# A change to a kernel

A Trainium2 kernel in Tile for eight cores. Each change is traced through the code before it is run; then its result is given, and at the end why.

## The inputs

From the reference program:

~~~python
D_MODEL = 2048
BATCH = 1
SEQ = 256
DEPTH = 1
FOX_HEADS = 8
FOX_HEAD_DIM = 128
FOX_WIDTH = FOX_HEADS * FOX_HEAD_DIM
NSA_HEADS = 8
NSA_KV_GROUPS = 2
NSA_HPG = NSA_HEADS // NSA_KV_GROUPS
NSA_QK_DIM = 192
NSA_V_DIM = 128
NSA_WIDTH = NSA_HEADS * NSA_V_DIM
CMP_BLOCK = 32
CMP_STRIDE = 16
CMP_HIDDEN = 256
SEL_BLOCK = 64
SEL_TOPK = 16
SEL_LOCAL = 2
FORCE_SCORE = 1.0e4
WINDOW = 512
Q_BLOCK = 128
SEL_Q_CHUNK = 32
KV_K = NSA_KV_GROUPS * NSA_QK_DIM
KV_V = NSA_KV_GROUPS * NSA_V_DIM
D_FF = -(-(8 * D_MODEL) // (3 * 256)) * 256
RMS_EPS = 1e-6
IN_SPLITS = (FOX_WIDTH, FOX_WIDTH, FOX_WIDTH, FOX_HEADS,
             NSA_HEADS * NSA_QK_DIM, KV_K, KV_V, KV_K, KV_V, KV_K, KV_V,
             3 * NSA_HEADS, D_MODEL, D_MODEL)
D_IN = sum(IN_SPLITS)
kernel_name = "hybrid_fox_nsa_gated_parallel_block"
~~~

The reference program's inputs, by name, type and shape, before any split over the cores:

~~~text
x: bfloat16 [1, 256, 2048]
norm_attn: bfloat16 [1, 2048]
w_in: bfloat16 [1, 2048, 10656]
fox_f_bias: bfloat16 [1, 8]
fox_q_gain: bfloat16 [1, 128]
fox_k_gain: bfloat16 [1, 128]
nsa_q_gain: bfloat16 [1, 192]
nsa_kc_gain: bfloat16 [1, 192]
nsa_ks_gain: bfloat16 [1, 192]
nsa_kw_gain: bfloat16 [1, 192]
cmp_pe_k: bfloat16 [1, 32, 192]
cmp_w1_k: bfloat16 [1, 6144, 256]
cmp_w2_k: bfloat16 [1, 256, 192]
cmp_pe_v: bfloat16 [1, 32, 128]
cmp_w1_v: bfloat16 [1, 4096, 256]
cmp_w2_v: bfloat16 [1, 256, 128]
w_up_fox: bfloat16 [1, 1024, 2048]
w_up_nsa: bfloat16 [1, 1024, 2048]
w_out: bfloat16 [1, 2048, 2048]
norm_ffn: bfloat16 [1, 2048]
w_ffn_gate: bfloat16 [1, 2048, 5632]
w_ffn_up: bfloat16 [1, 2048, 5632]
w_ffn_down: bfloat16 [1, 5632, 2048]
~~~

## The kernel

This version passes the check below. Parts that the changes do not touch are left out, as marked.

~~~python
import ml_dtypes
import numpy as np
from concourse import bass, mybir
BF = mybir.dt.bfloat16
F32 = mybir.dt.float32
F16 = mybir.dt.float16
ALU = mybir.AluOpType
ACT = mybir.ActivationFunctionType
AX = mybir.AxisListType
GROUPS = [list(range(8))]
ALL = ("core_a", "core_b", "hbm")
NEG = -1.0e30
EPS = 1e-6
C_ID, C_U, C_FM, C_N0, C_N1, C_CB, C_W = 0, 128, 384, 512, 640, 896, 928
def input_shard_spec():
    return {
        "cmp_w1_k": (None, ALL, None),
        "cmp_w1_v": (None, ALL, None),
        "cmp_pe_k": (None, ALL, None),
        "cmp_pe_v": (None, ALL, None),
        "w_up_fox": (None, None, ALL),
        "w_up_nsa": (None, None, ALL),
# ... lines 23 to 28 left out
def _constants():
# ... lines 30 to 38 left out
    for h in range(8):
# ... lines 40 to 43 left out
        for t in range(2):
# ... lines 45 to 47 left out
            c[h, :, C_CB + t * 16 + 15] = NEG * 1.0e-5
    return c.astype(ml_dtypes.bfloat16)
def kernel(tc, ins, outs):
    nc = tc.nc
    V, S, G, PE = nc.vector, nc.scalar, nc.gpsimd, nc.tensor
    pid_sp, pid_s, pid_g = nc.sync.partition_id(), S.partition_id(), G.partition_id()
    const_d = nc.inline_tensor(_constants(), name="blk_consts")
    w_in = ins["w_in"][0].rearrange("(k p) c -> p k c", p=128)
# ... lines 56 to 58 left out
    SYNC = mybir.DependencyInfo(mybir.DependencyClass.Sync, mybir.DependencyReason.DATA)
    def load(dst, src, depth=3, after=None):
        i = nc.sync.dma_start(out=dst, in_=src)
        if len(loads) >= depth:
            tc.add_manual_dep(i.ins, loads[-depth].ins.name, SYNC, reason="load pacing")
        if after is not None:
            tc.add_manual_dep(i.ins, after.ins.name, SYNC, reason="exchange first")
        loads.append(i)
        return i
    with (
        tc.sbuf_pool(name="wts", bufs=1) as wp,
        tc.sbuf_pool(name="sb", bufs=1) as sb,
        tc.sbuf_pool(name="tmp", bufs=2) as tp,
        tc.psum_pool(name="pt", bufs=2) as pt,
        tc.psum_pool(name="pm", bufs=6) as pm,
        tc.manual_schedule(),
    ):
        rx1 = sb.tile([128, 12288], BF, name="rx1")
        kvall = sb.tile([128, 2, 8, 243], F16, name="kvall")
        parts = rx1[:, 4096:6144].bitcast(F32).rearrange("p (r c) -> p r c", r=8)
        oall = rx1[:, 8192:12288].rearrange("p (t r m q) -> p t r m q", t=2, r=8, m=2)
        hall = rx1[:, :].rearrange("p (i r t) -> p i r t", i=6, r=8)
        rx2 = sb.tile([128, 4096], BF, name="rx2")
        mall = rx2[:, :].rearrange("p (t r m q) -> p t r m q", t=2, r=8, m=2)
        yall = rx2[:, :].rearrange("p (t r c) -> p t r c", t=2, r=8)
        xall = sb.tile([128, 2, 8, 2, 128], BF, name="xall")
        ssall = sb.tile([8, 256], F32, name="ssall")
        ar = [wp.tile([128, n], BF, name=f"ar{i}") for i, n in enumerate([8192, 8192, 8192])]
# ... lines 87 to 89 left out
        w_q0 = wp.tile([128, 8, 256], BF, name="w_vm")
# ... lines 91 to 93 left out
        w1v = ar[2][:, 4096:5120].rearrange("p (j c) -> p j c", j=4)
        w2k = ar[2][:, 5120:5504].rearrange("p (m c) -> p m c", m=2)
        w2v = ar[2][:, 5504:5760].rearrange("p (m c) -> p m c", m=2)
        sg_t = sb.tile([128, 1040], F32, name="sg")
        sg = sg_t[:, 0:1024].rearrange("p (m c t) -> p m c t", m=2, c=2)
        fxs = sg_t[:].bitcast(F16).rearrange("p (r q) -> p r q", r=8)
        fxr = rx1[:, 0:2080].bitcast(F16).rearrange("p (r q) -> p r q", r=8)
        wd_t = [wp.tile([128, 8, 256], BF, name=f"wd{i}") for i in range(6)]
        w_up = wd_t[4:6]
        idt = sb.tile([128, 128], BF, name="idt")
        S.dma_start(out=idt[:], in_=const_d[0, :, C_ID:C_ID + 128])
        graw = sb.tile([16, 128], BF, name="graw")
        S.dma_start(out=graw[:], in_=ins["norm_attn"][0].rearrange("(k p) -> k p", p=128))
# ... lines 107 to 109 left out
        for h in range(2):
            load(w_kv[:, 8 * h:8 * h + 8, :], w_in[:, 8 * h:8 * h + 8, bass.ds(4616 + pid_sp * 243, 256)])
        cst = sb.tile([128, C_W], BF, name="cst")
        S.dma_start(out=cst[:], in_=const_d[bass.ds(pid_s, 1), :, :].rearrange("o p c -> (o p) c"))
        grow = sb.tile([24, 128], BF, name="grow")
        G.memset(grow[:], 0.0)
        for nme, r0 in [("fox_q_gain", 0), ("fox_k_gain", 1)]:
            G.dma_start(out=grow[r0:r0 + 1, :], in_=ins[nme][:, :])
        perow = sb.tile([16, 128], BF, name="perow")
        G.memset(perow[:], 0.0)
        G.dma_start(out=perow[0:8, 0:96], in_=ins["cmp_pe_k"][0].rearrange("j (h d) -> (j h) d", h=2))
        G.dma_start(out=perow[8:12, :], in_=ins["cmp_pe_v"][0])
        for n, nme in enumerate(["nsa_q_gain", "nsa_kc_gain", "nsa_ks_gain", "nsa_kw_gain"]):
            G.dma_start(out=grow[2 + 2 * n:4 + 2 * n, 0:96], in_=ins[nme][0].rearrange("(h d) -> h d", h=2))
        G.dma_start(out=grow[10:12, :], in_=ins["norm_ffn"][0].rearrange("(h d) -> h d", h=2))
        fb = sb.tile([128, 8], BF, name="fb")
        G.dma_start(out=fb[:], in_=ins["fox_f_bias"][0].partition_broadcast(128))
        def load_wg(m, after=None):
            for h in range(2):
                load(wd_t[2 * m + h][:], w_in[:, 8 * h:8 * h + 8, bass.ds(6560 + m * 2048 + pid_sp * 256, 256)], after=after if h == 0 else None)
        for h in range(2):
            load(w_f[:, 8 * h:8 * h + 8, :], w_in[:, 8 * h:8 * h + 8, bass.ds(pid_sp * 384, 392)])
        load(w_q[0], w_in[:, 0:8, bass.ds(3080 + pid_sp * 192, 256)])
        ident = idt[:]
        G.memset(fxs, 0.0)
        ones_b = cst[:, C_U + 128:C_U + 256]
        warm = sb.tile([128, 512], BF, name="warm")
        V.memset(warm[:], 0.0)
        ones_f = sb.tile([128, 128], F32, name="ones_f")
        V.memset(ones_f[:], 1.0)
        epsT = sb.tile([128, 1], F32, name="epsT")
        V.memset(epsT[:], EPS)
        id16 = sb.tile([128, 128], F16, name="id16")
        V.tensor_copy(id16[:], ident)
        def rsqrt(out, ssq, n):
            l = tp.tile(list(out.shape), F32, name="rs_l")
            S.activation(l[:], ssq, ACT.Ln, scale=1.0 / n, bias=epsT[0:out.shape[0], :])
            S.activation(out, l[:], ACT.Exp, scale=-0.5)
        wps = pm.tile([128, 512], F32, name="mps")
        def keep_warm(n):
            for _ in range(n):
                PE.matmul(wps[:], warm[:, 0:128], warm[:], start=True, stop=True)
        keep_warm(14)
        r = sb.tile([128, 2], F32, name="r")
        gT = sb.tile([128, 16], F32, name="gT")
        xh = wp.tile([128, 2, 2048], F16, name="w_o")
        xT = sb.tile([128, 16, 256], F16, name="xT")
        xjunk = xT[:, 0:4, :].rearrange("p k t -> p (k t)")
        sa = [sb.tile([128, 1], F32, name=f"sa{t}") for t in range(2)]
        sv = [sb.tile([128, 1], F32, name=f"sv{t}") for t in range(2)]
# ... lines 160 to 170 left out
        pid_v = V.partition_id()
        gps = pt.tile([128, 16], BF, name="tps")
        PE.transpose(gps[:], graw[:], ident[0:16, 0:16])
        V.tensor_copy(gT[:], gps[:])
        psk = [pm.tile([128, 512], F32, name="mps") for _ in range(2)]
        xps = [(pm if kk < 3 else pt).tile([128, 4, 256], F16, name="mps" if kk < 3 else "tps") for kk in range(4)]
# ... lines 177 to 194 left out
        ) as cc:
            sems = list(cc.sems)
            def bcast(dst, src, pattern, acquire, **kw):
                s = sems.pop(0)
                kw = kw or {"repeat": pattern}
                inc = cc.remote_dma_broadcast_einops(dst, src, remote_sem=s, **kw)
                cc.wait_inc(s, inc, acquire=acquire)
            kv_sb = sb.tile([128, 2, 243], F16, name="kv_sb")
# ... lines 203 to 213 left out
            def gate_part(m, c, hf):
                if c == 0 and hf == 0:
                    gate_ps[m] = pm.tile([128, 2, 256], F32, name="mps")
                for k in range(8 * hf, 8 * hf + 8):
                    PE.matmul(gate_ps[m][:, c, :], wd_t[2 * m + k // 8][:, k % 8, c * 128:(c + 1) * 128], xT[:, k, :], start=k == 0, stop=k == 15)
            def gate_finish(m):
                zz = tp.tile([128, 2, 256], F32, name="f2", bufs=3)
                S.activation(zz[:], gate_ps[m][:], ACT.Exp, scale=-1.0)
                S.activation(zz[:], zz[:], ACT.Ln, bias=1.0)
                S.activation(sg[:, m, :, :], zz[:], ACT.Exp, scale=-1.0)
            xo = sb.tile([128, 2, 256], BF, name="xo")
            G.tensor_copy(xo[:], x_sb[:, :, bass.ds(pid_g * 256, 256)])
            id_f = sb.tile([128, 128], F32, name="id_f")
            G.tensor_copy(id_f[:], ident)
            gc_ps = pt.tile([128, 24], BF, name="tps")
            PE.transpose(gc_ps[:], grow[:], ident[0:24, 0:24])
            gc = sb.tile([128, 24], F32, name="gc")
            V.tensor_copy(gc[:], gc_ps[:])
            pe_ps = pt.tile([128, 16], BF, name="tps")
            PE.transpose(pe_ps[:], perow[:], ident[0:16, 0:16])
            peT = sb.tile([128, 16], F32, name="peT")
            V.tensor_copy(peT[:], pe_ps[:])
            gfox = sb.tile([128, 1], F32, name="gfox")
            V.scalar_tensor_tensor(gfox[:], gc[:, 0:1], 128.0 ** -0.5, gc[:, 1:2], ALU.mult, ALU.mult)
            gns = sb.tile([96, 3, 2], F32, name="gns")
            for n in range(3):
                V.scalar_tensor_tensor(gns[:, n, :], gc[0:96, 2:4], 192.0 ** -0.5, gc[0:96, 4 + 2 * n:6 + 2 * n], ALU.mult, ALU.mult)
            blk_k = sb.tile([96, 2, 4, 32], F16, name="blk_k")
            blk_v = sb.tile([128, 4, 32], F16, name="blk_v")
            G.memset(blk_k[:], 0.0)
            G.memset(blk_v[:], 0.0)
            fps = [pm.tile([128, 392], F32, name="mps") for _ in range(2)]
            def fox_proj(t, ks):
                for k in ks:
                    PE.matmul(fps[t][:], xT[:, k, t * 128:(t + 1) * 128], w_f[:, k, :], start=k == 0, stop=k == 15)
            def fox_evict(t, copy, p):
                copy(fxs[:, :, 256 + t], fps[t][:, 384:392])
                for j in range(3):
                    slot = fxs[:, bass.ds((p * 3 + j) % 8, 1), t * 128:(t + 1) * 128].rearrange("p o q -> p (o q)")
                    copy(slot, fps[t][:, j * 128:(j + 1) * 128])
                V.tensor_tensor(fxs[:, :, 258 + t], fps[t][:, 384:392], fxs[:, :, 256 + t], ALU.subtract)
            fox_proj(0, range(16))
            fox_proj(1, range(8))
            def windows(src, p):
                v = src[:, :, bass.ds(p * 4, 228)]
                return [v[:, :, j:j + 225:16] for j in range(4)]
            for h in range(2):
                ps = pt.tile([128, 2, 256], F16, name="tps")
                for g in range(2):
                    for t in range(2):
                        PE.transpose(ps[0:96, g, t * 128:(t + 1) * 128], kvf[:, t, g * 192 + h * 96:g * 192 + h * 96 + 96], id16[:])
                for j, wv in enumerate(windows(ps[0:96], pid_s if h else pid_v)):
                    dst = blk_k[:, h, j, :].rearrange("p (g i) -> p g i", g=2)[:, :, 0:15]
                    if h:
                        S.activation(dst, wv, ACT.Identity, bias=peT[0:96, 2 * j + h:2 * j + h + 1])
                    else:
                        V.tensor_scalar(dst, wv, peT[0:96, 2 * j + h:2 * j + h + 1], None, ALU.add)
            ps = pm.tile([128, 2, 256], F16, name="mps")
            for g in range(2):
                for t in range(2):
                    PE.transpose(ps[:, g, t * 128:(t + 1) * 128], kvf[:, t, 384 + g * 128:512 + g * 128], id16[:])
            for j, wv in enumerate(windows(ps, pid_v)):
                V.tensor_scalar(blk_v[:, j, :].rearrange("p (g i) -> p g i", g=2)[:, :, 0:15], wv, peT[:, 8 + j:9 + j], None, ALU.add)
            fox_proj(1, range(8, 16))
            fox_evict(0, S.copy, pid_s)
            kn = sb.tile([128, 2, 2, 192], F16, name="kn")
            ks_ss = sb.tile([128, 2, 2], F32, name="ks_ss")
            rk = sb.tile([128, 2, 2], F32, name="rk")
            vv = [kvf[:, :, bass.ds(1024 + 640 * n + (pid_g // 4) * 128, 128)] for n in range(2)]
            kk_s, kk_v = ([kvf[:, :, bass.ds(640 + 640 * n + (p // 4) * 192, 192)] for n in range(2)] for p in (pid_s, pid_v))
            for n in range(2):
                for t in range(2):
                    jk = tp.tile([128, 192], BF, name="jk")
                    S.activation(jk[:], kk_s[n][:, t, :], ACT.Square, accum_out=ks_ss[:, n, t:t + 1])
            rsqrt(rk[:], ks_ss[:], 192)
            eg = sb.tile([128, 2, 3], F32, name="eg")
            S.activation(eg[:], kvf[:, :, bass.ds(pid_s * 3 + 1920, 3)], ACT.Exp, scale=-1.0)
            fox_evict(1, V.tensor_copy, pid_v)
            bcast(fxr, fxs, None, [fxr], rearrange="R p S q -> S p R q")
            for n in range(2):
                for t in range(2):
                    V.tensor_scalar(kn[:, n, t, :], kk_v[n][:, t, :], rk[:, n, t:t + 1], None, ALU.mult)
            V.tensor_scalar(eg[:], eg[:], 1.0, None, ALU.add)
            V.reciprocal(eg[:], eg[:])
            part_sb = sb.tile([128, 4, 32], F32, name="part_sb")
            psc = pm.tile([128, 4, 32], F32, name="mps")
            for m in range(2):
                for n in range(8):
                    PE.matmul(psc[:, m, :], w1k[:, n % 2, n // 2, m:256:2], blk_k[:, n % 2, n // 2, :], start=n == 0, stop=n == 7)
            for m in range(2):
                for n in range(4):
                    PE.matmul(psc[:, 2 + m, :], w1v[:, n, m:256:2], blk_v[:, n, :], start=n == 0, stop=n == 3)
            i_part = V.tensor_copy(part_sb[:], psc[:])
            bcast(parts, part_sb[:].rearrange("p m i -> p (m i)"), "R p c -> S p R c", [parts])
            load_wg(0, after=i_part)
            load_wg(1)
            for m, nme in enumerate(["w_up_fox", "w_up_nsa"]):
                load(w_up[m][:], ins[nme][0].rearrange("(k p) c -> p k c", p=128))
            def fx(p, n):
                return fxr[:, bass.ds((p + 8 * n) // 3, 1), 0:256].rearrange("p o (t q) -> p (o t) q", t=2)
            vn = sb.tile([128, 2, 2, 128], F16, name="vn")
            for n in range(2):
                G.tensor_copy(vn[:, n, :, :], vv[n])
            fv = sb.tile([128, 2, 128], F16, name="fv")
            G.tensor_copy(fv[:], fx(pid_g, 2))
            qps = [pm.tile([128, 192], F32, name="mps") for _ in range(2)]
            def q_proj(t):
                for k in range(16):
                    PE.matmul(qps[t][:], xT[:, k, t * 128:(t + 1) * 128], w_q[k // 8][:, k % 8, 0:192], start=k == 0, stop=k == 15)
            q_proj(0)
            fss = sb.tile([128, 2, 2], F32, name="fss")
            frs = sb.tile([128, 2, 2], F32, name="frs")
            for n in range(2):
                for t in range(2):
                    jk = tp.tile([128, 192], BF, name="jk")
                    S.activation(jk[:, 0:128], fx(pid_s, n)[:, t, :], ACT.Square, accum_out=fss[:, n, t:t + 1])
            rsqrt(frs[:], fss[:], 128)
            z = sb.tile([128, 2], F32, name="z")
            V.tensor_tensor(z[:], fxr[:, 7, 256:258], fxr[:, 7, 258:260], ALU.add)
            V.tensor_tensor(z[:], z[:], fb[:, bass.ds(pid_v, 1)].to_broadcast([128, 2]), ALU.add)
            az = sb.tile([128, 2], F32, name="az")
            S.activation(az[:], z[:], ACT.Abs)
            S.activation(az[:], az[:], ACT.Exp, scale=-1.0)
            S.activation(az[:], az[:], ACT.Ln, bias=1.0)
            V.tensor_scalar(z[:], z[:], -1.0, 0.0, ALU.mult, ALU.max)
            V.tensor_tensor(z[:], z[:], az[:], ALU.add)
            zh = sb.tile([128, 2, 2], F32, name="zh")
            zhb = sb.tile([128, 2], BF, name="zhb")
            V.tensor_copy(zhb[:], z[:])
            V.tensor_copy(zh[:, 0, :], zhb[:])
            V.tensor_tensor(zh[:, 1, :], z[:], zh[:, 0, :], ALU.subtract)
            L = sb.tile([128, 2, 2, 128], BF, name="L")
            for n in range(2):
                for t in range(2):
                    (V if t == 0 else G).tensor_scalar(L[:, n, t, :], ones_b, zh[:, n, t:t + 1], None, ALU.mult)
            qss = sb.tile([128, 2], F32, name="qss")
            rq = sb.tile([128, 2], F32, name="rq")
            jk = tp.tile([128, 192], BF, name="jk")
            S.activation(jk[:], qps[0][:], ACT.Square, accum_out=qss[:, 0:1])
            q_proj(1)
            hp = sb.tile([128, 4, 15], F32, name="hp")
            pv = parts.rearrange("p r (m g i) -> p m g i r", m=4, g=2)
            V.tensor_reduce(hp[:], pv[:, :, bass.ds(pid_v // 4, 1), 0:15, :].rearrange("p m o i r -> p (m o) i r"), AX.X, ALU.add)
            eh = sb.tile([128, 4, 15], F32, name="eh")
            S.activation(eh[:], hp[:], ACT.Exp, scale=-1.0)
            S.activation(eh[:], eh[:], ACT.Ln, bias=1.0)
            S.activation(eh[:], eh[:], ACT.Exp, scale=-1.0)
            hs = sb.tile([128, 4, 15], BF, name="hs")
            jk = tp.tile([128, 192], BF, name="jk")
            S.activation(jk[:], qps[1][:], ACT.Square, accum_out=qss[:, 1:2])
            rsqrt(rq[:], qss[:], 192)
            fn = sb.tile([128, 2, 2, 128], F16, name="fn")
            for n in range(2):
                for t in range(2):
                    V.tensor_scalar(fn[:, n, t, :], fx(pid_v, n)[:, t, :], frs[:, n, t:t + 1], None, ALU.mult)
            V.tensor_tensor(hs[:], eh[:], hp[:], ALU.mult)
            qn = sb.tile([128, 2, 192], F16, name="qn")
            S.activation(qn[:, 0, :], qps[0][:], ACT.Copy, scale=rq[:, 0:1])
            V.tensor_scalar(qn[:, 1, :], qps[1][:], rq[:, 1:2], None, ALU.mult)
            fqT = sb.tile([128, 256], F16, name="fqT")
            fkT = sb.tile([128, 256], F16, name="fkT")
            fT = []
            for n in range(2):
                ps = pm.tile([128, 256], F16, name="mps")
                fT.append(ps)
                for t in range(2):
                    PE.transpose(ps[:, t * 128:(t + 1) * 128], fn[:, n, t, :], id16[:])
            S.copy(fqT[:], fT[0][:])
            V.tensor_scalar(fkT[:], fT[1][:], gfox[:], None, ALU.mult)
            knT = sb.tile([96, 2, 2, 256], F16, name="knT")
            knp = []
            for n in range(2):
                ps = pt.tile([128, 2, 256], F16, name="tps")
                knp.append(ps)
                for h in range(2):
                    for t in range(2):
                        PE.transpose(ps[0:96, h, t * 128:(t + 1) * 128], kn[:, n, t, h * 96:(h + 1) * 96], id16[:])
            for h in range(2):
                S.activation(knT[:, 1, h, :], knp[1][0:96, h, :], ACT.Copy, scale=gns[:, 2, h:h + 1])
                V.tensor_scalar(knT[:, 0, h, :], knp[0][0:96, h, :], gns[:, 1, h:h + 1], None, ALU.mult)
            nqT = sb.tile([96, 2, 256], F16, name="nqT")
# ... lines 395 to 397 left out
            def load_gu(g, hf, **kw):
                ks = slice(8 * hf, 8 * hf + 8)
                load(w_gu[:, ks, g, :], wv[g][:, ks, 0:256], **kw)
            def load_guB(g, q4, **kw):
                ks = slice(4 * q4, 4 * q4 + 4)
                load(w_guB[g][:, ks, :], wv[g][:, ks, 256:704], **kw)
            oT = sb.tile([128, 2, 2, 128], BF, name="oT")
            def fox_scores(t):
                w = 128 * (t + 1)
                ps = pm.tile([128, 512], F32, name="mps")
                PE.matmul(ps[:, 0:w], fqT[:, t * 128:(t + 1) * 128], fkT[:, 0:w], start=True, stop=False)
                PE.matmul(ps[:, t * 128:w], ident, cst[:, C_FM:C_FM + 128], start=False, stop=False)
                for n in range(2):
                    PE.matmul(ps[:, 0:w], L[:, n, 0, :], cst[:, C_U:C_U + w], start=False, stop=(t == 0 and n == 1))
                    if t == 1:
                        PE.matmul(ps[:, 128:256], L[:, n, 1, :], cst[:, C_U:C_U + 128], start=False, stop=n == 1)
                return ps[:, 0:w].rearrange("p (n w) -> p n w", n=1)
            def nsa_scores(t):
                w = 128 * (t + 1)
                ps = pm.tile([128, 2, 256], F32, name="mps")
                for n in range(2):
                    for h in range(2):
                        PE.matmul(ps[:, n, 0:w], nqT[:, h, t * 128:(t + 1) * 128], knT[:, n, h, 0:w], start=h == 0, stop=False)
                    PE.matmul(ps[:, n, 0:w], ident, cst[:, (C_N0 if t == 0 else C_N1):(C_N0 if t == 0 else C_N1) + w], start=False, stop=True)
                return ps[:, :, 0:w]
            def cmp_scores():
                ps = pm.tile([128, 2, 16], F32, name="mps")
                for t in range(2):
                    for h in range(2):
                        PE.matmul(ps[:, t, :], nqT[:, h, t * 128:(t + 1) * 128], kcT[:, h, :], start=h == 0, stop=False)
                    PE.matmul(ps[:, t, :], ident, cst[:, C_CB + 16 * t:C_CB + 16 * t + 16], start=False, stop=True)
                return ps[:]
            def sm_max(ps):
                nm = tp.tile([128, ps.shape[1]], F32, name="nm", bufs=5)
                V.tensor_reduce(nm[:], ps, AX.X, ALU.max, negate=True)
                return ps, nm
            def sm_exp(st):
                ps, nm = st
                N, w = ps.shape[1:]
                p = tp.tile([128, N, w], BF, name=f"p{N}{w}", bufs=1)
                sm = tp.tile([128, N], F32, name="sm", bufs=5)
                for n in range(N):
                    S.activation(p[:, n, :], ps[:, n, :], ACT.Exp, bias=nm[:, n:n + 1], accum_out=sm[:, n:n + 1])
                return p, sm
            def sm_norm(st, gate=None):
                p, sm = st
                V.reciprocal(sm[:], sm[:])
                for n in range(p.shape[1]):
                    if gate is None:
                        V.tensor_scalar(p[:, n, :], p[:, n, :], sm[:, n:n + 1], None, ALU.mult)
                    else:
                        V.tensor_scalar(p[:, n, :], p[:, n, :], sm[:, n:n + 1], gate[:, n:n + 1], ALU.mult, ALU.mult)
            def transposed(st, copy):
                p = st[0]
                N, w = p.shape[1:]
                nb, kk = (w + 127) // 128, min(w, 128)
                ps = pt.tile([128, N, nb, 128], BF, name="tps")
                for n in range(N):
                    for b in range(nb):
                        PE.transpose(ps[0:kk, n, b, :], p[:, n, b * 128:b * 128 + kk], ident)
                pT = tp.tile([128, N, nb, 128], BF, name=f"pT{N}{w}", bufs=1)
                copy(pT[0:kk], ps[0:kk])
                return pT
            i_o = []
            for g, hf in [(0, 0), (0, 1), (1, 0)]:
                load_gu(g, hf)
            def out_T(t, fT, nT, cT):
                po = pm.tile([128, 2, 128], F32, name="mps")
                for b in range(t + 1):
                    PE.matmul(po[:, 0, :], fv[:, b, :], fT[:, 0, b, :], start=b == 0, stop=b == t)
                for n in range(2):
                    for b in range(t + 1):
                        PE.matmul(po[:, 1, :], vn[:, n, b, :], nT[:, n, b, :], start=n + b == 0, stop=False)
                PE.matmul(po[:, 1, :], vc[:], cT[0:15, t, 0, :], start=False, stop=True)
                i_o.append(S.copy(oT[:, t], po[:]))
                bcast(oall[:, t], oT[:, t], "R p m q -> S p R m q", [oall[:, t]])
            pkc = pm.tile([128, 512], F32, name="mps")
            for m in range(2):
                PE.matmul(pkc[0:15, 0:192], hs[:, m, :], w2k[:, m, :], start=m == 0, stop=m == 1)
            for m in range(2):
                PE.matmul(pkc[0:15, 256:384], hs[:, 2 + m, :], w2v[:, m, :], start=m == 0, stop=m == 1)
            kss = sb.tile([15, 1], F32, name="kss")
            krs = sb.tile([15, 1], F32, name="krs")
            jk = tp.tile([128, 192], BF, name="jk")
            S.activation(jk[0:15, :], pkc[0:15, 0:192], ACT.Square, accum_out=kss[:])
            rsqrt(krs[:], kss[:], 192)
            f0 = fox_scores(0)
            f1 = fox_scores(1)
            qp = pm.tile([96, 2, 256], F16, name="mps")
            for t in range(2):
                for h in range(2):
                    PE.transpose(qp[:, h, t * 128:(t + 1) * 128], qn[:, t, h * 96:(h + 1) * 96], id16[:])
            V.tensor_copy(nqT[:], qp[:])
            kcn = sb.tile([15, 192], F16, name="kcn")
            V.tensor_scalar(kcn[:], pkc[0:15, 0:192], krs[:], None, ALU.mult)
            f0 = sm_max(f0)
            n0 = nsa_scores(0)
            ps = pt.tile([96, 2, 16], F16, name="tps")
            for h in range(2):
                PE.transpose(ps[:, h, 0:15], kcn[:, h * 96:(h + 1) * 96], id16[0:15, 0:15])
            kcT = sb.tile([96, 2, 16], F16, name="kcT")
            G.memset(kcT[:], 0.0)
            for h in range(2):
                V.tensor_scalar(kcT[:, h, 0:15], ps[:, h, 0:15], gns[:, 0, h:h + 1], None, ALU.mult)
            f0 = sm_exp(f0)
            f1 = sm_exp(sm_max(f1))
            n1 = nsa_scores(1)
            n0 = sm_exp(sm_max(n0))
            vc = sb.tile([15, 128], F16, name="vc")
            S.copy(vc[:], pkc[0:15, 256:384])
            cc_ = cmp_scores()
            cc_ = sm_exp(sm_max(cc_))
            n1 = sm_exp(sm_max(n1))
            gate_part(0, 0, 0)
            sm_norm(f0)
            sm_norm(f1)
            Tf0 = transposed(f0, V.tensor_copy)
            Tf1 = transposed(f1, S.copy)
            sm_norm(n0, eg[:, 0, 1:3])
            gate_part(0, 0, 1)
            Tn0 = transposed(n0, V.tensor_copy)
            sm_norm(cc_, eg[:, :, 0:1].rearrange("p t o -> p (t o)"))
            sm_norm(n1, eg[:, 1, 1:3])
            gate_part(0, 1, 0)
            Tc = transposed(cc_, V.tensor_copy)
            Tn1 = transposed(n1, S.copy)
            out_T(0, Tf0, Tn0, Tc)
            gate_part(0, 1, 1)
# ... lines 526 to 529 left out
            def gate_tok(ps, t):
                for k in range(16):
                    PE.matmul(ps, wd_t[2 + k // 8][:, k % 8, 128:256], xT[:, k, t * 128:(t + 1) * 128], start=k == 0, stop=k == 15)
            def sigmoid(out, z, tmp):
                S.activation(tmp, z, ACT.Exp, scale=-1.0)
                S.activation(tmp, tmp, ACT.Ln, bias=1.0)
                S.activation(out, tmp, ACT.Exp, scale=-1.0)
            gate_tok(gate_ps[1][:, 1, 0:128], 0)
            zz = tp.tile([128, 512], F32, name="f2", bufs=3)
            sgf = sg.rearrange("p m c t -> p (m c t)")
            sigmoid(sgf[:, 512:896], gate_ps[1][:].rearrange("p c t -> p (c t)")[:, 0:384], zz[:, 0:384])
            w_o = wp.tile([128, 16, 256], BF, name="w_o")
# ... lines 542 to 544 left out
            mg = sb.tile([128, 2, 2, 128], BF, name="mg")
            i_mg = [None]
            def merge(t):
                tok = slice(t * 128, (t + 1) * 128)
                pr = tp.tile([128, 2, 2, 128], F32, name="pr")
                def up(ps, m, c):
                    for R in range(8):
                        PE.matmul(ps, w_up[m][:, R, c * 128:(c + 1) * 128], oall[:, t, R, m, :], start=R == 0, stop=R == 7)
                ps = pm.tile([128, 2, 128], F32, name="mps")
# ... lines 554 to 556 left out
                for c in range(2):
                    ps = pm.tile([128, 128], F32, name="mps")
# ... lines 559 to 562 left out
            x1T = sb.tile([128, 2, 256], F32, name="x1T")
            x1g = sb.tile([128, 2, 2, 128], BF, name="x1g")
            sq = tp.tile([128, 2, 256], BF, name="sqb")
            ss1 = sb.tile([1, 256], F32, name="ss1")
            i_x1 = [None]
            def w_out(t):
                tok = slice(t * 128, (t + 1) * 128)
                pss = []
                for c in range(2):
                    ps = pm.tile([128, 128], F32, name="mps")
# ... lines 573 to 581 left out
            glt = pm.tile([128, 128], F32, name="mps")
# ... lines 583 to 586 left out
            xoT = sb.tile([128, 2, 256], BF, name="xoT")
            ps = pt.tile([128, 2, 256], BF, name="tps")
# ... lines 589 to 592 left out
            xoG = tp.tile([128, 2, 256], F32, name="f2", bufs=3)
# ... lines 594 to 600 left out
            w5 = wp.tile([128, 16, 2, 64], BF, name="w_vm")
# ... lines 602 to 606 left out
            def ffn_mm(out, i, g, t=None):
                for k in range(16):
                    rhs = xall[:, :, k // 2, k % 2, :] if t is None else xall[:, t, k // 2, k % 2, :]
                    if i < 2:
                        w = w_gu[:, k, g, i * 128:i * 128 + 128]
                    elif i < 5:
                        w = w_guB[g][:, k, (i - 2) * 128:(i - 1) * 128]
                    else:
                        w = w5[:, k, :, :].rearrange("p g c -> p (g c)")
                    PE.matmul(out, w, rhs, start=k == 0, stop=k == 15)
            x1o = sb.tile([128, 2, 256], F32, name="x1o")
            def own_rows(t):
                ps = pm.tile([128, 256], F32, name="mps")
                for c in range(2):
                    PE.transpose(ps[:, c * 128:(c + 1) * 128], x1T[:, c, t * 128:(t + 1) * 128], id_f[:])
                S.copy(x1o[:, t, :], ps[:])
            def sum_squares():
                ps1 = pm.tile([1, 512], F32, name="mps")
                for c in range(2):
                    PE.matmul(ps1[:, 0:256], ones_b[:, 0:1], sq[:, c, :], start=c == 0, stop=c == 1)
                V.tensor_copy(ss1[:], ps1[:, 0:256])
                bcast(ssall[:], ss1[:], "R p t -> S (R p) t", [ssall[:]])
            own_rows(0)
            r2B = sb.tile([128, 1, 256], F32, name="r2B")
            def ffn_tail(i, ps):
                n = 128 if i < 5 else 64
                gu = tp.tile([128, 2, 256], F32, name="f2", bufs=3)
# ... lines 634 to 638 left out
                th = tp.tile([128, 256], F32, name="th")
                S.activation(th[0:n, :], gu[0:n, 0, :], ACT.Tanh, scale=0.5)
                V.scalar_tensor_tensor(th[0:n, :], th[0:n, :], 1.0, gu[0:n, 0, :], ALU.add, ALU.mult)
                hT = tp.tile([128, 256], BF, name="hT", bufs=3)
# ... lines 643 to 647 left out
            for i in range(6):
                ps = pm.tile([128, 2, 256], F32, name="mps")
# ... lines 650 to 656 left out
                elif i < 5:
                    ffn_mm(ps[:, 0, :], i, 0)
                    if i == 1:
                        r2_ps = pm.tile([128, 512], F32, name="mps")
# ... lines 661 to 671 left out
            y = sb.tile([128, 2, 256], BF, name="y")
            for t, c0, n_c in [(0, 0, 256), (1, 0, 128), (1, 128, 128)]:
                cs, tok = slice(c0, c0 + n_c), slice(t * 128, (t + 1) * 128)
                ps = pm.tile([128, 512], F32, name="mps")
# ... lines 676 to 685 left out
~~~

## The check

Each version is built for the chip and then run in the instruction-level simulator with its race detector on. The run must end, and the outputs must be finite and agree with the reference within bounds. A version can fail by a data race, a semaphore race, a deadlock, NaN or inf, wrong values, a read of memory that it has not written, or a refusal by the build. The simulator fills memory that was never written with NaN and refuses most reads of bytes that still belong to an earlier tile. Tile gives a tile its slot at its first write; tiles of one tag take their slots in the order in which the code first writes them, while other ready work may be reordered; a deadlock over slots is found when the kernel is built.

## Change 1, to the kernel above

~~~diff
--- before.py
+++ after.py
@@ -75,7 +75,7 @@
     ):
         rx1 = sb.tile([128, 12288], BF, name="rx1")
         kvall = sb.tile([128, 2, 8, 243], F16, name="kvall")
-        parts = rx1[:, 4096:6144].bitcast(F32).rearrange("p (r c) -> p r c", r=8)
+        parts = rx1[:, 4096:5120].rearrange("p (r c) -> p r c", r=8)
         oall = rx1[:, 8192:12288].rearrange("p (t r m q) -> p t r m q", t=2, r=8, m=2)
         hall = rx1[:, :].rearrange("p (i r t) -> p i r t", i=6, r=8)
         rx2 = sb.tile([128, 4096], BF, name="rx2")
@@ -97,7 +97,9 @@
         sg_t = sb.tile([128, 1040], F32, name="sg")
         sg = sg_t[:, 0:1024].rearrange("p (m c t) -> p m c t", m=2, c=2)
         fxs = sg_t[:].bitcast(F16).rearrange("p (r q) -> p r q", r=8)
+        fxs_z = sg_t[:].rearrange("p (r q) -> p r q", r=8)[:, :, 128:130]
         fxr = rx1[:, 0:2080].bitcast(F16).rearrange("p (r q) -> p r q", r=8)
+        fxr_z = rx1[:, 0:2080].bitcast(F32).rearrange("p (r q) -> p r q", r=8)[:, :, 128:130]
         wd_t = [wp.tile([128, 8, 256], BF, name=f"wd{i}") for i in range(6)]
         w_up = wd_t[4:6]
         idt = sb.tile([128, 128], BF, name="idt")
@@ -247,13 +249,26 @@
                 for k in ks:
                     PE.matmul(fps[t][:], xT[:, k, t * 128:(t + 1) * 128], w_f[:, k, :], start=k == 0, stop=k == 15)
             def fox_evict(t, copy, p):
-                copy(fxs[:, :, 256 + t], fps[t][:, 384:392])
+                copy(fxs_z[:, :, t], fps[t][:, 384:392])
                 for j in range(3):
                     slot = fxs[:, bass.ds((p * 3 + j) % 8, 1), t * 128:(t + 1) * 128].rearrange("p o q -> p (o q)")
-                    copy(slot, fps[t][:, j * 128:(j + 1) * 128])
-                V.tensor_tensor(fxs[:, :, 258 + t], fps[t][:, 384:392], fxs[:, :, 256 + t], ALU.subtract)
+                    i = copy(slot, fps[t][:, j * 128:(j + 1) * 128])
+                return i
             fox_proj(0, range(16))
             fox_proj(1, range(8))
+            kn = sb.tile([128, 2, 2, 192], F16, name="kn")
+            ks_ss = sb.tile([128, 2, 2], F32, name="ks_ss")
+            rk = sb.tile([128, 2, 2], F32, name="rk")
+            vv = [kvf[:, :, bass.ds(1024 + 640 * n + (pid_g // 4) * 128, 128)] for n in range(2)]
+            kk_s, kk_v = ([kvf[:, :, bass.ds(640 + 640 * n + (p // 4) * 192, 192)] for n in range(2)] for p in (pid_s, pid_v))
+            for n in range(2):
+                for t in range(2):
+                    jk = tp.tile([128, 192], BF, name="jk")
+                    S.activation(jk[:], kk_s[n][:, t, :], ACT.Square, accum_out=ks_ss[:, n, t:t + 1])
+            rsqrt(rk[:], ks_ss[:], 192)
+            vn = sb.tile([128, 2, 2, 128], F16, name="vn")
+            for n in range(2):
+                G.tensor_copy(vn[:, n, :, :], vv[n])
             def windows(src, p):
                 v = src[:, :, bass.ds(p * 4, 228)]
                 return [v[:, :, j:j + 225:16] for j in range(4)]
@@ -274,28 +289,13 @@
                     PE.transpose(ps[:, g, t * 128:(t + 1) * 128], kvf[:, t, 384 + g * 128:512 + g * 128], id16[:])
             for j, wv in enumerate(windows(ps, pid_v)):
                 V.tensor_scalar(blk_v[:, j, :].rearrange("p (g i) -> p g i", g=2)[:, :, 0:15], wv, peT[:, 8 + j:9 + j], None, ALU.add)
+            for n in range(2):
+                for t in range(2):
+                    V.tensor_scalar(kn[:, n, t, :], kk_v[n][:, t, :], rk[:, n, t:t + 1], None, ALU.mult)
             fox_proj(1, range(8, 16))
             fox_evict(0, S.copy, pid_s)
-            kn = sb.tile([128, 2, 2, 192], F16, name="kn")
-            ks_ss = sb.tile([128, 2, 2], F32, name="ks_ss")
-            rk = sb.tile([128, 2, 2], F32, name="rk")
-            vv = [kvf[:, :, bass.ds(1024 + 640 * n + (pid_g // 4) * 128, 128)] for n in range(2)]
-            kk_s, kk_v = ([kvf[:, :, bass.ds(640 + 640 * n + (p // 4) * 192, 192)] for n in range(2)] for p in (pid_s, pid_v))
-            for n in range(2):
-                for t in range(2):
-                    jk = tp.tile([128, 192], BF, name="jk")
-                    S.activation(jk[:], kk_s[n][:, t, :], ACT.Square, accum_out=ks_ss[:, n, t:t + 1])
-            rsqrt(rk[:], ks_ss[:], 192)
-            eg = sb.tile([128, 2, 3], F32, name="eg")
-            S.activation(eg[:], kvf[:, :, bass.ds(pid_s * 3 + 1920, 3)], ACT.Exp, scale=-1.0)
-            fox_evict(1, V.tensor_copy, pid_v)
-            bcast(fxr, fxs, None, [fxr], rearrange="R p S q -> S p R q")
-            for n in range(2):
-                for t in range(2):
-                    V.tensor_scalar(kn[:, n, t, :], kk_v[n][:, t, :], rk[:, n, t:t + 1], None, ALU.mult)
-            V.tensor_scalar(eg[:], eg[:], 1.0, None, ALU.add)
-            V.reciprocal(eg[:], eg[:])
-            part_sb = sb.tile([128, 4, 32], F32, name="part_sb")
+            i_fx = fox_evict(1, V.tensor_copy, pid_v)
+            part_sb = sb.tile([128, 4, 32], BF, name="part_sb")
             psc = pm.tile([128, 4, 32], F32, name="mps")
             for m in range(2):
                 for n in range(8):
@@ -303,54 +303,38 @@
             for m in range(2):
                 for n in range(4):
                     PE.matmul(psc[:, 2 + m, :], w1v[:, n, m:256:2], blk_v[:, n, :], start=n == 0, stop=n == 3)
-            i_part = V.tensor_copy(part_sb[:], psc[:])
+            S.copy(part_sb[:], psc[:])
             bcast(parts, part_sb[:].rearrange("p m i -> p (m i)"), "R p c -> S p R c", [parts])
-            load_wg(0, after=i_part)
+            bcast(fxr, fxs, None, [fxr], rearrange="R p S q -> S p R q")
+            load_wg(0, after=i_fx)
             load_wg(1)
             for m, nme in enumerate(["w_up_fox", "w_up_nsa"]):
                 load(w_up[m][:], ins[nme][0].rearrange("(k p) c -> p k c", p=128))
             def fx(p, n):
                 return fxr[:, bass.ds((p + 8 * n) // 3, 1), 0:256].rearrange("p o (t q) -> p (o t) q", t=2)
-            vn = sb.tile([128, 2, 2, 128], F16, name="vn")
-            for n in range(2):
-                G.tensor_copy(vn[:, n, :, :], vv[n])
-            fv = sb.tile([128, 2, 128], F16, name="fv")
-            G.tensor_copy(fv[:], fx(pid_g, 2))
+            knT = sb.tile([96, 2, 2, 256], F16, name="knT")
+            for n in range(2):
+                ps = pt.tile([128, 2, 256], F16, name="tps")
+                for h in range(2):
+                    for t in range(2):
+                        PE.transpose(ps[0:96, h, t * 128:(t + 1) * 128], kn[:, n, t, h * 96:(h + 1) * 96], id16[:])
+                for h in range(2):
+                    if n:
+                        S.activation(knT[:, 1, h, :], ps[0:96, h, :], ACT.Copy, scale=gns[:, 2, h:h + 1])
+                    else:
+                        V.tensor_scalar(knT[:, 0, h, :], ps[0:96, h, :], gns[:, 1, h:h + 1], None, ALU.mult)
             qps = [pm.tile([128, 192], F32, name="mps") for _ in range(2)]
-            def q_proj(t):
+            qss = sb.tile([128, 2], F32, name="qss")
+            rq = sb.tile([128, 2], F32, name="rq")
+            eg = sb.tile([128, 2, 3], F32, name="eg")
+            S.activation(eg[:], kvf[:, :, bass.ds(pid_s * 3 + 1920, 3)], ACT.Exp, scale=-1.0)
+            V.tensor_scalar(eg[:], eg[:], 1.0, None, ALU.add)
+            V.reciprocal(eg[:], eg[:])
+            for t in range(2):
                 for k in range(16):
                     PE.matmul(qps[t][:], xT[:, k, t * 128:(t + 1) * 128], w_q[k // 8][:, k % 8, 0:192], start=k == 0, stop=k == 15)
-            q_proj(0)
-            fss = sb.tile([128, 2, 2], F32, name="fss")
-            frs = sb.tile([128, 2, 2], F32, name="frs")
-            for n in range(2):
-                for t in range(2):
-                    jk = tp.tile([128, 192], BF, name="jk")
-                    S.activation(jk[:, 0:128], fx(pid_s, n)[:, t, :], ACT.Square, accum_out=fss[:, n, t:t + 1])
-            rsqrt(frs[:], fss[:], 128)
-            z = sb.tile([128, 2], F32, name="z")
-            V.tensor_tensor(z[:], fxr[:, 7, 256:258], fxr[:, 7, 258:260], ALU.add)
-            V.tensor_tensor(z[:], z[:], fb[:, bass.ds(pid_v, 1)].to_broadcast([128, 2]), ALU.add)
-            az = sb.tile([128, 2], F32, name="az")
-            S.activation(az[:], z[:], ACT.Abs)
-            S.activation(az[:], az[:], ACT.Exp, scale=-1.0)
-            S.activation(az[:], az[:], ACT.Ln, bias=1.0)
-            V.tensor_scalar(z[:], z[:], -1.0, 0.0, ALU.mult, ALU.max)
-            V.tensor_tensor(z[:], z[:], az[:], ALU.add)
-            zh = sb.tile([128, 2, 2], F32, name="zh")
-            zhb = sb.tile([128, 2], BF, name="zhb")
-            V.tensor_copy(zhb[:], z[:])
-            V.tensor_copy(zh[:, 0, :], zhb[:])
-            V.tensor_tensor(zh[:, 1, :], z[:], zh[:, 0, :], ALU.subtract)
-            L = sb.tile([128, 2, 2, 128], BF, name="L")
-            for n in range(2):
-                for t in range(2):
-                    (V if t == 0 else G).tensor_scalar(L[:, n, t, :], ones_b, zh[:, n, t:t + 1], None, ALU.mult)
-            qss = sb.tile([128, 2], F32, name="qss")
-            rq = sb.tile([128, 2], F32, name="rq")
             jk = tp.tile([128, 192], BF, name="jk")
             S.activation(jk[:], qps[0][:], ACT.Square, accum_out=qss[:, 0:1])
-            q_proj(1)
             hp = sb.tile([128, 4, 15], F32, name="hp")
             pv = parts.rearrange("p r (m g i) -> p m g i r", m=4, g=2)
             V.tensor_reduce(hp[:], pv[:, :, bass.ds(pid_v // 4, 1), 0:15, :].rearrange("p m o i r -> p (m o) i r"), AX.X, ALU.add)
@@ -358,40 +342,66 @@
             S.activation(eh[:], hp[:], ACT.Exp, scale=-1.0)
             S.activation(eh[:], eh[:], ACT.Ln, bias=1.0)
             S.activation(eh[:], eh[:], ACT.Exp, scale=-1.0)
-            hs = sb.tile([128, 4, 15], BF, name="hs")
             jk = tp.tile([128, 192], BF, name="jk")
             S.activation(jk[:], qps[1][:], ACT.Square, accum_out=qss[:, 1:2])
             rsqrt(rq[:], qss[:], 192)
-            fn = sb.tile([128, 2, 2, 128], F16, name="fn")
-            for n in range(2):
-                for t in range(2):
-                    V.tensor_scalar(fn[:, n, t, :], fx(pid_v, n)[:, t, :], frs[:, n, t:t + 1], None, ALU.mult)
+            hs = sb.tile([128, 4, 15], BF, name="hs")
             V.tensor_tensor(hs[:], eh[:], hp[:], ALU.mult)
+            pkc = pm.tile([128, 512], F32, name="mps")
+            for m in range(2):
+                PE.matmul(pkc[0:15, 0:192], hs[:, m, :], w2k[:, m, :], start=m == 0, stop=m == 1)
+            for m in range(2):
+                PE.matmul(pkc[0:15, 256:384], hs[:, 2 + m, :], w2v[:, m, :], start=m == 0, stop=m == 1)
+            z = sb.tile([128, 2], F32, name="z")
+            V.tensor_tensor(z[:], fxr_z[:, 7, :], fb[:, bass.ds(pid_v, 1)].to_broadcast([128, 2]), ALU.add)
+            fss = sb.tile([128, 2, 2], F32, name="fss")
+            frs = sb.tile([128, 2, 2], F32, name="frs")
+            for n in range(2):
+                for t in range(2):
+                    jf = tp.tile([128, 128], BF, name="jf")
+                    V.tensor_tensor_reduce(jf[:], fx(pid_v, n)[:, t, :], fx(pid_v, n)[:, t, :], 1.0, 0.0, ALU.mult, ALU.add, fss[:, n, t:t + 1])
+            az = sb.tile([128, 2], F32, name="az")
+            S.activation(az[:], z[:], ACT.Abs)
+            S.activation(az[:], az[:], ACT.Exp, scale=-1.0)
+            S.activation(az[:], az[:], ACT.Ln, bias=1.0)
+            V.tensor_scalar(z[:], z[:], -1.0, 0.0, ALU.mult, ALU.max)
             qn = sb.tile([128, 2, 192], F16, name="qn")
             S.activation(qn[:, 0, :], qps[0][:], ACT.Copy, scale=rq[:, 0:1])
             V.tensor_scalar(qn[:, 1, :], qps[1][:], rq[:, 1:2], None, ALU.mult)
+            V.tensor_tensor(z[:], z[:], az[:], ALU.add)
+            rsqrt(frs[:], fss[:], 128)
+            kss = sb.tile([15, 1], F32, name="kss")
+            krs = sb.tile([15, 1], F32, name="krs")
+            jk = tp.tile([128, 192], BF, name="jk")
+            S.activation(jk[0:15, :], pkc[0:15, 0:192], ACT.Square, accum_out=kss[:])
+            rsqrt(krs[:], kss[:], 192)
+            zh = sb.tile([128, 2, 2], F32, name="zh")
+            zhb = sb.tile([128, 2], BF, name="zhb")
+            V.tensor_copy(zhb[:], z[:])
+            nqT = sb.tile([96, 2, 256], F16, name="nqT")
+            qp = pm.tile([96, 2, 256], F16, name="mps")
+            for t in range(2):
+                for h in range(2):
+                    PE.transpose(qp[:, h, t * 128:(t + 1) * 128], qn[:, t, h * 96:(h + 1) * 96], id16[:])
+            V.tensor_copy(zh[:, 0, :], zhb[:])
+            V.tensor_copy(nqT[:], qp[:])
+            V.tensor_tensor(zh[:, 1, :], z[:], zh[:, 0, :], ALU.subtract)
+            fn = sb.tile([128, 2, 2, 128], F16, name="fn")
+            for n in range(2):
+                for t in range(2):
+                    V.tensor_scalar(fn[:, n, t, :], fx(pid_v, n)[:, t, :], frs[:, n, t:t + 1], None, ALU.mult)
+            kcn = sb.tile([15, 192], F16, name="kcn")
+            V.tensor_scalar(kcn[:], pkc[0:15, 0:192], krs[:], None, ALU.mult)
+            kcT = sb.tile([96, 2, 16], F16, name="kcT")
+            G.memset(kcT[:], 0.0)
+            fv = sb.tile([128, 2, 128], F16, name="fv")
+            G.tensor_copy(fv[:], fx(pid_g, 2))
+            L = sb.tile([128, 2, 2, 128], BF, name="L")
+            for n in range(2):
+                for t in range(2):
+                    V.tensor_scalar(L[:, n, t, :], ones_b, zh[:, n, t:t + 1], None, ALU.mult)
             fqT = sb.tile([128, 256], F16, name="fqT")
             fkT = sb.tile([128, 256], F16, name="fkT")
-            fT = []
-            for n in range(2):
-                ps = pm.tile([128, 256], F16, name="mps")
-                fT.append(ps)
-                for t in range(2):
-                    PE.transpose(ps[:, t * 128:(t + 1) * 128], fn[:, n, t, :], id16[:])
-            S.copy(fqT[:], fT[0][:])
-            V.tensor_scalar(fkT[:], fT[1][:], gfox[:], None, ALU.mult)
-            knT = sb.tile([96, 2, 2, 256], F16, name="knT")
-            knp = []
-            for n in range(2):
-                ps = pt.tile([128, 2, 256], F16, name="tps")
-                knp.append(ps)
-                for h in range(2):
-                    for t in range(2):
-                        PE.transpose(ps[0:96, h, t * 128:(t + 1) * 128], kn[:, n, t, h * 96:(h + 1) * 96], id16[:])
-            for h in range(2):
-                S.activation(knT[:, 1, h, :], knp[1][0:96, h, :], ACT.Copy, scale=gns[:, 2, h:h + 1])
-                V.tensor_scalar(knT[:, 0, h, :], knp[0][0:96, h, :], gns[:, 1, h:h + 1], None, ALU.mult)
-            nqT = sb.tile([96, 2, 256], F16, name="nqT")
             wv = [ins[n][0].rearrange("(k p) c -> p k c", p=128) for n in ("w_ffn_gate", "w_ffn_up")]
             w_gu = ar[0][:].rearrange("p (k g c) -> p k g c", k=16, g=2)
             w_guB = [ar[1 + g][:, 0:7168].rearrange("p (k c) -> p k c", k=16) for g in range(2)]
@@ -471,43 +481,31 @@
                 PE.matmul(po[:, 1, :], vc[:], cT[0:15, t, 0, :], start=False, stop=True)
                 i_o.append(S.copy(oT[:, t], po[:]))
                 bcast(oall[:, t], oT[:, t], "R p m q -> S p R m q", [oall[:, t]])
-            pkc = pm.tile([128, 512], F32, name="mps")
-            for m in range(2):
-                PE.matmul(pkc[0:15, 0:192], hs[:, m, :], w2k[:, m, :], start=m == 0, stop=m == 1)
-            for m in range(2):
-                PE.matmul(pkc[0:15, 256:384], hs[:, 2 + m, :], w2v[:, m, :], start=m == 0, stop=m == 1)
-            kss = sb.tile([15, 1], F32, name="kss")
-            krs = sb.tile([15, 1], F32, name="krs")
-            jk = tp.tile([128, 192], BF, name="jk")
-            S.activation(jk[0:15, :], pkc[0:15, 0:192], ACT.Square, accum_out=kss[:])
-            rsqrt(krs[:], kss[:], 192)
-            f0 = fox_scores(0)
-            f1 = fox_scores(1)
-            qp = pm.tile([96, 2, 256], F16, name="mps")
-            for t in range(2):
-                for h in range(2):
-                    PE.transpose(qp[:, h, t * 128:(t + 1) * 128], qn[:, t, h * 96:(h + 1) * 96], id16[:])
-            V.tensor_copy(nqT[:], qp[:])
-            kcn = sb.tile([15, 192], F16, name="kcn")
-            V.tensor_scalar(kcn[:], pkc[0:15, 0:192], krs[:], None, ALU.mult)
-            f0 = sm_max(f0)
             n0 = nsa_scores(0)
+            n1 = nsa_scores(1)
+            fT = []
+            for n in range(2):
+                ps = pm.tile([128, 256], F16, name="mps")
+                fT.append(ps)
+                for t in range(2):
+                    PE.transpose(ps[:, t * 128:(t + 1) * 128], fn[:, n, t, :], id16[:])
+            S.copy(fqT[:], fT[0][:])
+            V.tensor_scalar(fkT[:], fT[1][:], gfox[:], None, ALU.mult)
             ps = pt.tile([96, 2, 16], F16, name="tps")
             for h in range(2):
                 PE.transpose(ps[:, h, 0:15], kcn[:, h * 96:(h + 1) * 96], id16[0:15, 0:15])
-            kcT = sb.tile([96, 2, 16], F16, name="kcT")
-            G.memset(kcT[:], 0.0)
             for h in range(2):
                 V.tensor_scalar(kcT[:, h, 0:15], ps[:, h, 0:15], gns[:, 0, h:h + 1], None, ALU.mult)
-            f0 = sm_exp(f0)
+            n0 = sm_exp(sm_max(n0))
+            f0 = fox_scores(0)
+            f1 = fox_scores(1)
+            cc_ = cmp_scores()
+            f0 = sm_exp(sm_max(f0))
             f1 = sm_exp(sm_max(f1))
-            n1 = nsa_scores(1)
-            n0 = sm_exp(sm_max(n0))
+            cc_ = sm_exp(sm_max(cc_))
+            n1 = sm_exp(sm_max(n1))
             vc = sb.tile([15, 128], F16, name="vc")
             S.copy(vc[:], pkc[0:15, 256:384])
-            cc_ = cmp_scores()
-            cc_ = sm_exp(sm_max(cc_))
-            n1 = sm_exp(sm_max(n1))
             gate_part(0, 0, 0)
             sm_norm(f0)
             sm_norm(f1)
~~~

### Trace

1. The diff, hunk by hunk.
 - `parts` becomes a BF view of `rx1[:, 4096:5120]`, 8 rows of 128.
 - New F32 views `fxs_z` (on `sg_t`) and `fxr_z` (on `rx1`) cover columns 128:130 of each row.
 - `fox_evict` writes F32 gate logits and returns its last copy. The f16 high/low pair goes.
 - `ks_ss`, `rk`, `vn` and the declaration of `kn` move ahead of the window work.
 - `part_sb` becomes BF and is written by `S.copy`. The `parts` broadcast now precedes the `fxr` broadcast. `load_wg(0)` follows `i_fx`.
 - `knT` is built earlier, from two `tps` tiles. `eg` moves after the broadcasts.
 - `pkc`, `kss`, `qp`, `nqT`, `kcn`, `kcT` and `fv` move up. `fss` comes from `V.tensor_tensor_reduce` with new tag `jf`. `L` is all on V.
 - The score section is reordered to n0, n1, fT, f0, f1, cc. `vc` is copied after all the exponentials.

2. View arithmetic. `sg_t` has 1040 F32, and 8 × 130 = 1040. Row r starts at byte 520r, and F32 columns 128:130 are bytes 512 to 519 of the row. In f16 these are columns 256:260, exactly the old high and low columns. The q data, f16 columns 0:256, end at byte 511, so no write hits another. `fxr` is 2080 BF = 1040 F32, so `fxr_z` matches. `parts` takes 8 × 128 = 1024 BF, 4096:5120, above `fxr` (0:2080) and below `oall` (8192).

3. Who writes the bytes read under `fxr_z`? `copy(fxs_z[:, :, t], fps[t][:, 384:392])` writes both columns of all eight rows for t = 0 and 1. The other slots hold zeros from `G.memset(fxs, 0.0)`. The broadcast sends row r to core r, with `acquire=[fxr]` covering bytes 0 to 4159 of `rx1`. `fxr_z[:, 7, :]` is the row from core 7, whose columns 384:392 are 7 × 384 + 384 = 3072 onward, the gate logits. The F32 value equals what the old sum approximated, so the result is no less exact.

4. Could moving F32 bits through an F16 access pattern harm them? Source and destination are both F16, so there is no cast and the bytes travel unchanged. Some halves will spell an f16 NaN, since low mantissa bits are arbitrary. No arithmetic instruction reads those halves as f16: `fx` slices 0:256 and `z` reads the F32 view. Whether the simulator inspects copied halves by their nominal dtype is not visible in the code, so this remains a doubt without a printed fault.

5. Dependencies on `sg_t` and `rx1`. All new views are of the same tiles, so the overlaps are tracked. For t = 0, S writes the z column and three slots. For t = 1, V writes another column and other halves of the slots. The broadcast comes after both in program order and therefore waits for both. Gate sigmoids write `sg` much later, after the same broadcast read as before.

6. Broadcast order. Each `bcast` pops its own semaphore from `sems`, in the same order on every core, and the number of pops is unchanged. Sending `parts` needs `psc`, which needs `blk_k`, `blk_v` and weights, none of them from `fxr`. Suppose one engine must wait for `parts` before sending `fxr`: every core sends `parts` first, so no cycle across cores closes. `vn` on G needs only `kvf`, which the following window transposes read as well, so G is not made to wait on a later send.

7. BF parts. `S.copy(part_sb[:], psc[:])` reads PSUM and writes SBUF, legal for ScalarE. The reduce reads BF and writes F32 `hp`, so its accumulation is not low precision. Each partial loses about 2^-9 relative. `hs` was already BF, so the error stays of the size already tolerated.

8. `load_wg(0, after=i_fx)`. `i` ends as the j = 2 copy of `fox_evict(1, ...)`, a V instruction like the old `i_part`. It depends on `fox_proj(1)` and not on the gate weights, so the load is delayed but never circular.

9. PSUM slots of `mps`, six in all, by program order of first writes. The first part gives `fps` ×2, the blk_v `ps` and `psc`. After their copies come `qps` ×2 and `pkc`, three live. `qn` frees both `qps`, then `qp` joins `pkc`. The `nqT` copy frees `qp`. n0, n1, fT0 and fT1 join `pkc`: five. The `fqT` and `fkT` copies free two, and n0's exponential frees one, leaving `pkc` and n1. Then f0, f1 and cc make five.

10. Suspicion: does keeping `pkc` until `S.copy(vc[:], pkc[0:15, 256:384])` starve cc or the gate tile? At cc five tiles are live, within six. `gate_part(0, 0, 0)` comes after the exponentials of f0, f1, cc and n1 and after the `vc` copy, so all five have been freed. `sm_norm` reads the SBUF `p`, not PSUM. Should `wps` stay live through an omitted `keep_warm`, the peak is six, still within the pool. Assignment from the free pool therefore holds. A fixed rotation would set f0 against `pkc`, but slots come at first write from what is free.

11. Slots of `tps` from `gc_ps` to the transposed p's: `gc_ps`, `pe_ps`, two window tiles, two knT tiles, the kcn tile, then the transposed p's. Each is evicted right after its transposes, before a third is wanted. The knT evictions need `gns`, written by V long before. `kn` is written on V before the transposes and reads `rk` from S, whose inputs depend only on `kvf`.

12. In-order engine queues around the moved block. V: hp reduce, `hs`, z add, four `fss`, negated z, `qn` half, z + az, `zhb`, `zh`, `nqT`. S: eh, qss, `rq`, az, `qn` half, frs, kss, krs. `frs` waits for `fss`, which on V needs only `fxr`. `kss` waits for `pkc`, which needs `hs`. `nqT` waits for PE transposes of `qn`, and `kcn` waits for krs. Every wait points to an earlier line, so no ring appears. The in-place z update after Abs gets a tracked wait.

13. `V.tensor_tensor_reduce(jf[:], x, x, 1.0, 0.0, ALU.mult, ALU.add, fss[...])`: both inputs are the same SBUF slice, starting on the same partition, so the different-quadrant hazard in the Trainium skill's VectorE page does not arise. The accumulator is F32, the discarded product BF. Its value is the sum of squares over 128, as before. The Trainium skill does not say how the builder orders the positional arguments. The two immediates, two ops and final accumulator fit a multiply-then-add reading.

14. Remaining reads. `kcT` is zeroed by G before V fills 0:15, so column 15 is finite. `fv` and `L` are written before `out_T` and `fox_scores`. `vc` exists before `out_T` is called. The p tags differ (1128, 1256, 2128, 2256, 216), and `nm` and `sm` have five buffers for five softmaxes. `w2k` and `w2v` in `ar[2]` are now read earlier, so later FFN loads over them gain slack. New SBUF is `jf`, 512 bytes, less 256 from `part_sb`.

15. Weighing. Slots, waits, views and arithmetic all close. The riskiest new access is the F32 logit carried in F16 columns. `fxr_z` closes it, as the same four bytes written through `fxs_z`. The remaining doubts are a NaN check on nominal f16 data and the builder's handling of the new reduce. Neither is established by the lines, so the forecast is a pass.

Verdict before the run: it passes the check (chance of passing: 66 in 100).

### Result

The version produced NaN or inf.

~~~text
concourse.bass_interp.WorkerFailure: Worker process crashed during simulation: 1 (exit code 1), 2 (exit code 1), 3 (exit code 1), 4 (exit code 1), 5 (exit code 1), 6 (exit code 1), 7 (exit code 1), 8 (exit code 1)
Worker 1 raised bass_rust.NonfiniteError: sg_126 has 10 nan elements, 0.030048076923076924%
(The other workers' errors are in this exception's `raised`, and on stderr.)
~~~

## Trying a fix

Step 4's doubt is the fault. In worker 1's line, 10 nan elements at 0.030048076923076924% make 33280 = 128 x 260 elements: one F16 row slice of `sg`, sent by the `fxr` broadcast. The repair must send those bytes as a dtype in which every element is finite.

~~~diff
--- before.py
+++ after.py
@@ -98,7 +98,9 @@
         sg = sg_t[:, 0:1024].rearrange("p (m c t) -> p m c t", m=2, c=2)
         fxs = sg_t[:].bitcast(F16).rearrange("p (r q) -> p r q", r=8)
-        fxs_z = sg_t[:].rearrange("p (r q) -> p r q", r=8)[:, :, 128:130]
+        fxs_w = sg_t[:].rearrange("p (r q) -> p r q", r=8)
+        fxs_z = fxs_w[:, :, 128:130]
         fxr = rx1[:, 0:2080].bitcast(F16).rearrange("p (r q) -> p r q", r=8)
-        fxr_z = rx1[:, 0:2080].bitcast(F32).rearrange("p (r q) -> p r q", r=8)[:, :, 128:130]
+        fxr_w = rx1[:, 0:2080].bitcast(F32).rearrange("p (r q) -> p r q", r=8)
+        fxr_z = fxr_w[:, :, 128:130]
         wd_t = [wp.tile([128, 8, 256], BF, name=f"wd{i}") for i in range(6)]
         w_up = wd_t[4:6]
@@ -306,5 +308,5 @@
             S.copy(part_sb[:], psc[:])
             bcast(parts, part_sb[:].rearrange("p m i -> p (m i)"), "R p c -> S p R c", [parts])
-            bcast(fxr, fxs, None, [fxr], rearrange="R p S q -> S p R q")
+            bcast(fxr_w, fxs_w, None, [fxr_w], rearrange="R p S q -> S p R q")
             load_wg(0, after=i_fx)
             load_wg(1)
~~~

In F32 the logits are finite. A pair of finite f16 values also reads as finite F32, because an all-ones F32 exponent needs all-ones f16 exponent bits in the upper half. Rows stay 520 bytes, and tiles, waits and slots do not change. The risks are the broadcast's handling of F32 with `rearrange` and a race or wrong value that the early stop hid. The new reduce has perhaps not run yet. A pass is likely. Chance of passing: 85 in 100.

The patched version passed the check.

The run confirms that the refusal came from sending `sg` as F16: with only the three broadcast views in F32, all checks pass. It proves nothing of a chip, where the patched version was not run. The row bytes sent and the later reads are the same as before, so the patch only quiets the check. It gives up no overlap and no part of the change.

## Why change 1 failed

The rule comes from the message and the passing run: the simulator refuses NaN in the float source of a `rearrange` broadcast, judged by the dtype of the view, although nothing computes on it there. Before the change, columns 256 to 259 held genuine f16 numbers, a rounded value and its remainder.

Only the simulator's check objects: source and destination share a dtype, so the code asks for a copy without a cast.

The trace in hindsight. Step 4 asked the right question and left it as a doubt "without a printed fault". It weighed only arithmetic reads, while the stated check fails a version for NaN or inf and does not limit that to arithmetic.

The count was never made. Each receiver's row holds two F32 values on each of 128 partitions, so 256 low halves. About one pattern in 32 is an f16 NaN, which gives about 8 for uniform bits, so NaNs were nearly certain. Step 15 called the access closed because the same four bytes return, which answers the value and not the dtype of the transfer.

Step 6 allowed that an engine might wait for `parts` before sending `fxr`. `cc.wait_inc` holds no engine by default, so that case does not arise. Step 1 lists `fv` among the tiles that move up, but its copy moves down, from before `qps` to after `kcT`; nothing in the failure turns on this. The second doubt, the new reduce, stands unchanged in the patched version, which passed.

To carry over. When values of one dtype are packed into a buffer that a broadcast sends through a float view of another, as F32 values through F16 here, check the dtype under which the transfer reads the bytes and count how many elements can spell NaN; this simulator refused such a source even though nothing computed on it.
